# A change to a kernel

A Trainium2 kernel in Tile. Each change is traced through the code before it is run; then its result is given, and at the end why.

## The inputs

From the reference program:

~~~python
D_MODEL = 1024
BATCH = 1
SEQ = 1024
DEPTH = 2
CTX_LEN = 256
GRID_W = 64
MIX_WIDTH = D_MODEL
ATTN_HEADS = 4
ATTN_QK_DIM = 64
ATTN_V_DIM = 2 * ATTN_QK_DIM
Q_W = ATTN_HEADS * 2 * ATTN_QK_DIM
ATTN_WIDTH = ATTN_HEADS * ATTN_V_DIM
CONV_WIDTH = MIX_WIDTH - ATTN_WIDTH
CONV_GROUPS = 8
CONV_K = 3
K_OFF = Q_W
V_OFF = 2 * Q_W
B_OFF = V_OFF + ATTN_WIDTH
C_OFF = B_OFF + CONV_WIDTH
X_OFF = C_OFF + CONV_WIDTH
EVEN_IN = X_OFF + CONV_WIDTH
CHUNK = 128
CMLP_GROUPS = 4
CMLP_WIDTH = MIX_WIDTH
N_EXPERTS = 16
EXPERT_HIDDEN = D_MODEL
CAPACITY_FACTOR = 2
ROPE_THETA = 10000.0
NORM_EPS = 1e-6
Q_BLOCK = 128
N_EVEN = (DEPTH + 1) // 2
N_ODD = DEPTH // 2
kernel_name = "hybrid_diffattn_shortconv_chunkmlp_ecmoe_dit"
_first_inputs = setup_inputs
~~~

The reference program's inputs, by name, type and shape:

~~~text
x: float32 [1, 1024, 1024]
c: float32 [1, 1024]
ctx: float32 [1, 256, 1024]
c_ctx: float32 [1024]
w_mod: float32 [2, 1024, 6144]
b_mod: float32 [2, 6144]
norm1: float32 [2, 1024]
norm2: float32 [2, 1024]
even_w_in: float32 [1, 1024, 3072]
even_lambda: float32 [1, 4, 64]
even_subln: float32 [1, 128]
even_conv_w: float32 [1, 3, 512]
odd_w_in: float32 [1, 1024, 2048]
odd_v_norm: float32 [1, 1024]
odd_w_s: float32 [1, 4, 128, 128]
odd_b_s: float32 [1, 4, 128]
w_out: float32 [2, 1024, 1024]
w_router: float32 [2, 1024, 16]
w_gate: float32 [2, 16, 1024, 1024]
w_up: float32 [2, 16, 1024, 1024]
w_down: float32 [2, 16, 1024, 1024]
final_norm: float32 [1024]
~~~

## The kernel

This version passes the check below. Parts that the changes do not touch are left out, as marked.

~~~python
from contextlib import ExitStack
import concourse.bass as bass
import concourse.tile as tile
from concourse import mybir
F32 = mybir.dt.float32
F32R = mybir.dt.float32r
BF = mybir.dt.bfloat16
I32 = mybir.dt.int32
AF = mybir.ActivationFunctionType
OP = mybir.AluOpType
AX = mybir.AxisListType
PSUM = bass.MemoryType.PSUM
DRAM = bass.MemoryType.DRAM
P = 128
D = 1024
KC = 8
SEQ = 1024
NT = 8
CTX = 256
NCT = 2
HEADS = 4
NE = 16
CAP = 128
EPS = 1e-6
ARENA = 52 * 1024 - 64
SHAPES = {
    "sizes": (D, SEQ, CTX),
}
class Buf:
    def __init__(self, arena, off, words, ap):
        self.arena, self.off, self.words, self.ap = arena, off, words, ap
    def free(self):
        self.arena.release(self.off, self.words)
    def alias(self, shape, dt):
        return self.arena.view(self.off, shape, dt)
    def __getitem__(self, k):
        return self.ap[k]
class Arena:
    def __init__(self, nc, ctx, words):
        self.nc = nc
        self.base = (nc.sbuf_base + 63) // 64 * 64
        ctx.enter_context(nc.sbuf_tensor("arena", [P, words], F32))
        self.count = 0
        self.segs = [[0, words, 0]]
        self.clock = 0
        self.zone = {}
    def _find(self, words, lo, hi, at=False, pack=False):
        grid = min(words & -words, 1024)
        best = None
        segs = [[max(s, lo), min(s + n, hi), t] for s, n, t in self.segs if s < hi and s + n > lo]
        for i, (first, last, _) in enumerate(segs):
            for start in range(lo if at else (first + grid - 1) // grid * grid, last, grid):
# ... lines 53 to 62 left out
    def words(shape, dt):
        n = 1
        for s in shape:
            n *= s
        return n, ((n if dt != BF else (n + 1) // 2) + 15) // 16 * 16
    def room(self, shape, zone):
        return self._find(self.words(shape, F32)[1], *self.zone[zone]) is not None
    def alloc(self, shape, dt=F32, zone="work", at=None, pack=False):
        n, words = self.words(shape, dt)
        if zone == "work" and words <= 64:
            zone = "tiny"
        if at is not None:
            best = self._find(words, at, at + words, True)
        else:
            best = self._find(words, *self.zone[zone], pack=pack or zone in ("raw", "rows"))
        if best is None:
            raise RuntimeError(f"no room for {words} in {zone} {at} {self.zone.get(zone)}: {self.segs}")
        off = best[1]
        self._take(off, words)
        ap = self.view(off, shape, dt)
        return Buf(self, off, words, ap)
    def view(self, off, shape, dt):
        n, _ = self.words(shape, dt)
        self.count += 1
        t = self.nc.alloc_sbuf_tensor_at(f"buf{self.count}", [P, n], dt, offset=self.base + 4 * off)
        ap = t.ap()
        names = "abcd"[:len(shape)]
        if len(shape) > 1:
            ap = ap.rearrange(f"p ({' '.join(names)}) -> p {' '.join(names)}", **dict(zip(names, shape)))
        return ap
    def _take(self, off, words):
        out = []
        for s, n, t in self.segs:
            e = s + n
            if e <= off or s >= off + words:
                out.append([s, n, t])
                continue
            if s < off:
                out.append([s, off - s, t])
            if e > off + words:
                out.append([off + words, e - off - words, t])
        self.segs = out
    def release(self, off, words):
        self.clock += 1
        self.segs.append([off, words, self.clock])
        self.segs.sort()
class Net:
    def __init__(self, tc, ctx, a, out, manual=False):
# ... lines 111 to 113 left out
        ps = ctx.enter_context(tc.tile_pool(name="ps", bufs=1, space=PSUM))
        dr = ctx.enter_context(tc.tile_pool(name="dr", bufs=1, space=DRAM))
        self.A = Arena(self.nc, ctx, ARENA)
        self.PS = ps.tile([P, 8, 512], F32, name="psum")
        self.X = dr.tile([SEQ, D], F32, name="xbuf")
        self.H2 = dr.tile([SEQ, D], F32, name="h2buf")
        self.QD = dr.tile([NT, P, HEADS, 3, P], F32, name="qbuf")
        self.MD = dr.tile([NT, P, KC, 2, P], F32, name="mixbuf")
        self.MR = dr.tile([2, 4, D], F32, name="modrows")
        self.dbg = {}
    def bank(self, b, n=1):
        return self.PS[:, b:b + n, :].rearrange("p a b -> p (a b)")
    def split(self, hi, lo, src):
        self.nc.scalar.copy(hi, src)
        self.nc.vector.tensor_tensor(out=lo, in0=src, in1=hi.bitcast(F32), op=OP.subtract)
    def bcast_load(self, dst, src_row, n):
        self.nc.sync.dma_start(dst, bass.AP(tensor=src_row.tensor, offset=src_row.offset,
                                            ap=[[0, P], [1, n]]))
    def rsqrt(self, dst, ss, scale, n):
        nc, A = self.nc, self.A
# ... lines 134 to 144 left out
        for _ in range(3):
            if n == 1:
                nc.vector.scalar_tensor_tensor(t, dst, v, dst, op0=OP.mult, op1=OP.mult)
            else:
                nc.vector.tensor_tensor(out=t, in0=dst, in1=dst, op=OP.mult)
                nc.vector.tensor_tensor(out=t, in0=t, in1=v, op=OP.mult)
            nc.vector.scalar_tensor_tensor(dst, t, 1.5, dst, op0=OP.subtract, op1=OP.mult, reverse0=True)
        w.free()
    def constants(self):
        nc, A, a = self.nc, self.A, self.a
# ... lines 155 to 158 left out
        self.before = A.alloc([P], BF, zone="const")
        nc.vector.tensor_scalar(self.before.ap, ij.ap.bitcast(I32), 0.0, None, op0=OP.is_gt)
# ... lines 161 to 173 left out
        def put(r, n, ap):
            nc.sync.dma_start(rows[r:r + n, :], ap)
        put(0, 8, a["c"].rearrange("o (k p) -> (o k) p", p=P))
        put(8, 8, a["c_ctx"].rearrange("(k p) -> k p", p=P))
# ... lines 178 to 184 left out
        self.cols = A.alloc([P], zone="const")
        nc.scalar.copy(self.cols.ap, pt)
        rows.free()
        self.sc = A.alloc([2, KC], zone="const")
# ... lines 189 to 200 left out
        self.neglam = A.alloc([1], zone="const")
        nc.vector.tensor_tensor(out=self.neglam.ap, in0=e2[:, 1:2], in1=e2[:, 0:1], op=OP.subtract)
        nc.vector.tensor_scalar(self.neglam.ap, self.neglam.ap, -0.2, None, op0=OP.add)
        for b in (lam, pr, s2, e2):
            b.free()
    def first_mods(self):
        nc, A, a = self.nc, self.A, self.a
        acc = A.alloc([2 * D])
        rows = self.PS[0:1, 4:8, :]
        for k in range(KC):
            w = A.alloc([2 * D], zone="big")
            nc.sync.dma_start(w.ap, a["w_mod"][0, k * P:(k + 1) * P, 0:2 * D])
            if k == 0:
                nc.vector.tensor_scalar(acc.ap, w.ap, self.sc[:, 0, k:k + 1], None, op0=OP.mult)
# ... lines 215 to 222 left out
        row = A.alloc([2 * D])
        nc.scalar.copy(row[0:1, :], rows)
        pc = self.bank(3)[:, :16]
        for j in range(16):
# ... lines 227 to 229 left out
    def feature_cols(self, l, s, acc, bank=2):
        pc = self.bank(bank)[:, :16]
        for j in range(16):
            self.nc.tensor.matmul(pc[:, j:j + 1], acc[:, j * P:(j + 1) * P], self.onec.ap, start=True, stop=True)
        acc.free()
        self.finish_cols(l, s, pc)
    def finish_cols(self, l, s, pc):
        nc, A = self.nc, self.A
        m = A.alloc([16])
        nc.vector.tensor_tensor(out=m.ap, in0=pc, in1=self.cols[:, 48 + 16 * l:64 + 16 * l], op=OP.add)
        sh, sc = A.alloc([KC], zone="const"), A.alloc([KC], zone="const")
        nc.vector.tensor_copy(sh.ap, m[:, 0:8])
        nc.vector.scalar_tensor_tensor(sc.ap, m[:, 8:16], 1.0, self.cols[:, 16 + 8 * l:24 + 8 * l],
                                       op0=OP.add, op1=OP.mult)
        self.shift[l, s], self.scale[l, s] = sh, sc
        m.free()
    def late_mods(self, passes):
        nc, A, a = self.nc, self.A, self.a
        steps = [(l, c0, k, c) for l, c0 in passes for k in range(KC) for c in (0, D)]
        tiles, accs = {}, {}
        def fetch(i):
            if i >= len(steps):
                return
            l, c0, k, c = steps[i]
            w = A.alloc([D])
            nc.sync.dma_start(w.ap, a["w_mod"][l, k * P:(k + 1) * P, c0 + c:c0 + c + D])
            tiles[i] = w
        for i in range(2):
            fetch(i)
        for i, (l, c0, k, c) in enumerate(steps):
            if k == 0 and c == 0:
                acc = A.alloc([2 * D])
                if c0:
                    nc.vector.memset(acc.ap, 0.0)
                    nc.sync.dma_start(acc[0:1, :], a["b_mod"][l:l + 1, c0:c0 + 2 * D])
            fetch(i + 2)
            w = tiles.pop(i)
            if c0 == 0 and k == 0:
                nc.vector.tensor_scalar(acc[:, c:c + D], w.ap, self.sc[:, 0, k:k + 1], None, op0=OP.mult)
            else:
                nc.vector.scalar_tensor_tensor(acc[:, c:c + D], w.ap, self.sc[:, 0, k:k + 1], acc[:, c:c + D],
                                               op0=OP.mult, op1=OP.add)
            w.free()
            yield
            if k < KC - 1 or c == 0:
                continue
            if c0:
                for j in range(4):
                    pr = self.bank(7)[0:1, :]
                    nc.tensor.matmul(pr, self.onec.ap, acc[:, j * 512:(j + 1) * 512], start=True, stop=True)
                    row = A.alloc([512])
                    cols = slice((j % 2) * 512, (j % 2 + 1) * 512)
                    if c0 == 4 * D and j < 2:
                        g = A.alloc([512])
                        nc.sync.dma_start(g[0:1, :], a["norm2"][l:l + 1, cols])
                        nc.vector.scalar_tensor_tensor(row[0:1, :], pr, 1.0, g[0:1, :], op0=OP.add, op1=OP.mult)
                        g.free()
                    else:
                        nc.scalar.copy(row[0:1, :], pr)
                    nc.gpsimd.dma_start(self.MR[l:l + 1, (c0 - 2 * D) // D + j // 2, cols], row[0:1, :])
                    row.free()
                    yield
                acc.free()
            else:
                self.feature_cols(l, 0, acc, 7)
                yield
    def xn_tile(self, src, dst, banks):
        nc, A = self.nc, self.A
        x = A.alloc([D])
        nc.sync.dma_start(x.ap, src)
        sq = A.alloc([D])
        st = A.alloc([2])
        nc.scalar.activation(sq.ap, x.ap, AF.Square, accum_out=st[:, 0:1])
        self.rsqrt(st[:, 1:2], st[:, 0:1], 1.0 / D, 1)
        nc.vector.tensor_scalar(sq.ap, x.ap, st[:, 1:2], None, op0=OP.mult)
        pt = self.bank(banks, 2).rearrange("p (k n) -> p k n", k=KC)
        for k in range(KC):
            nc.tensor.transpose(pt[:, k, :], sq[:, k * P:(k + 1) * P], self.ident.ap)
        nc.scalar.copy(dst, pt)
        for b in (x, sq, st):
            b.free()
    def modulate(self, hi, lo, xn, scale, shift, n):
        nc, A = self.nc, self.A
        for k in range(KC):
            t = A.alloc([n])
            nc.scalar.activation(hi[:, k], xn[:, k], AF.Identity, bias=shift[:, k:k + 1], scale=scale[:, k:k + 1])
            nc.vector.tensor_scalar(t.ap, xn[:, k], scale[:, k:k + 1], shift[:, k:k + 1], op0=OP.mult, op1=OP.add)
            nc.vector.tensor_tensor(out=lo[:, k], in0=t.ap, in1=hi[:, k].bitcast(F32), op=OP.subtract)
            t.free()
    def conv_weights(self, cc):
        nc, A, a = self.nc, self.A, self.a
        w = {}
        for name, off in (("c", 2048), ("x", 2560), ("b", 1536)):
            raw = A.alloc([KC, P], zone="big")
            nc.sync.dma_start(raw.ap, a["even_w_in"][0].rearrange("(k p) n -> p k n", p=P)
                              [:, :, off + cc * P:off + (cc + 1) * P])
            hi, lo = A.alloc([KC, P], F32R, zone="big"), A.alloc([KC, P], F32R, zone="big")
            self.split(hi.ap, lo.ap, raw.ap)
            raw.free()
            w[name] = (hi, lo)
        return w
    def fmm(self, out, w, hT, n0, n):
        nc = self.nc
        (wh, wl), (hh, hl) = w, hT
        for k in range(KC):
            r = slice(n0, n0 + n)
            nc.tensor.matmul(out, wl[:, k, :], hh[:, k, r], start=(k == 0), stop=False)
            nc.tensor.matmul(out, wh[:, k, :], hl[:, k, r], start=False, stop=False)
            nc.tensor.matmul(out, wh[:, k, :], hh[:, k, r], start=False, stop=(k == KC - 1))
    def conv(self, cc, w, step):
        nc, A = self.nc, self.A
        bk = {"c": 0, "x": 2, "b": 4}
        for name in ("c", "x", "b"):
            for blk in range(2):
                self.fmm(self.bank(bk[name] + blk), w[name], self.hT, blk * 512, 512)
                step()
        gc = A.alloc([SEQ])
        nc.scalar.copy(gc.ap, self.bank(0, 2))
        u = A.alloc([SEQ])
        nc.vector.tensor_tensor(out=u.ap, in0=self.bank(2, 2), in1=gc.ap, op=OP.mult)
        y = gc
        cw = [self.cols[:, 32 + 4 * i + cc:33 + 4 * i + cc] for i in range(3)]
        nc.vector.tensor_scalar(y.ap, u.ap, cw[1], None, op0=OP.mult)
        nc.vector.scalar_tensor_tensor(y[:, 1:], u[:, :-1], cw[0], y[:, 1:], op0=OP.mult, op1=OP.add)
        nc.vector.scalar_tensor_tensor(y[:, :-1], u[:, 1:], cw[2], y[:, :-1], op0=OP.mult, op1=OP.add)
        nc.vector.tensor_tensor(out=y.ap, in0=self.bank(4, 2), in1=y.ap, op=OP.mult)
        m = A.alloc([2, SEQ], F32R)
        self.split(m[:, 0], m[:, 1], y.ap)
        for i in range(2):
            nc.gpsimd.dma_start(self.MD[:, :, HEADS + cc, i, :].rearrange("t p n -> p t n"),
                                m[:, i].bitcast(F32).rearrange("p (t n) -> p t n", t=NT))
        for b in (gc, u, m):
            b.free()
        for hi, lo in w.values():
            hi.free()
            lo.free()
    def head_weights(self, off, zone="big"):
        nc, A, a = self.nc, self.A, self.a
        raw = A.alloc([KC, P], zone=zone)
        nc.sync.dma_start(raw.ap, a["even_w_in"][0].rearrange("(k p) n -> p k n", p=P)[:, :, off:off + P])
        hi, lo = A.alloc([KC, P], F32R, zone=zone), A.alloc([KC, P], F32R, zone=zone)
        self.split(hi.ap, lo.ap, raw.ap)
        raw.free()
        return hi, lo
    def rope(self, dst, src, blk, scale):
        nc, A = self.nc, self.A
        r = slice(blk * 512, (blk + 1) * 512)
        kf = A.alloc([512])
        rot = A.alloc([512])
        nc.scalar.activation(kf.ap, src, AF.Copy, scale=scale)
        nc.vector.stream_shuffle(rot.ap, kf.ap, [(i + 16) % 32 for i in range(32)])
        nc.vector.tensor_tensor(out=rot.ap, in0=rot.ap, in1=self.sin[:, r], op=OP.mult)
        nc.vector.tensor_tensor(out=kf.ap, in0=kf.ap, in1=self.cos[:, r], op=OP.mult)
        nc.vector.tensor_tensor(out=dst, in0=kf.ap, in1=rot.ap, op=OP.add)
        kf.free()
        rot.free()
    def q_pass(self, h, w, step):
        nc, A = self.nc, self.A
        for blk in range(2):
            b = self.bank(2 * (h % 2) + blk)
            self.fmm(b, w, self.hT, blk * 512, 512)
            q = A.alloc([512])
            self.rope(q.ap, b, blk, 0.125)
            o = A.alloc([4, 3, P], F32R)
            q4 = q.ap.rearrange("p (t n) -> p t n", t=4)
            for m in range(2):
                s, d = slice(64 * m, 64 * m + 64), slice(64 - 64 * m, 128 - 64 * m)
                nc.scalar.copy(o[s, :, m, :], q4[s])
                nc.scalar.copy(o[d, :, m, :], q4[s])
                nc.vector.tensor_tensor(out=o[s, :, 2, :], in0=q4[s], in1=o[s, :, m, :].bitcast(F32), op=OP.subtract)
            nc.gpsimd.dma_start(self.QD[blk * 4:blk * 4 + 4, :, h].rearrange("t p i n -> p t i n"), o.ap.bitcast(F32))
            q.free()
            o.free()
            step()
        for x in w:
            x.free()
    def v_pass(self, w):
        nc = self.nc
        wh, wl = w
        for t in range(NT + NCT):
            hh, hl = self.hT if t < NT else self.cT
            r = slice((t % NT) * P, (t % NT + 1) * P)
            b = self.bank(4 + t % 2)
            for k in range(KC):
                nc.tensor.matmul(b, hl[:, k, r], wh[:, k, :], start=(k == 0), stop=False)
                nc.tensor.matmul(b, hh[:, k, r], wl[:, k, :], start=False, stop=False)
                nc.tensor.matmul(b, hh[:, k, r], wh[:, k, :], start=False, stop=(k == KC - 1))
            nc.scalar.copy(self.V[:, t, :], b)
    def k_pass(self, h, w):
        nc, A = self.nc, self.A
        kr = A.alloc([SEQ + CTX])
        for blk in range(2):
            b = self.bank(2 * (h % 2) + blk)
            self.fmm(b, w, self.hT, blk * 512, 512)
            self.rope(kr[:, blk * 512:(blk + 1) * 512], b, blk, 1.0)
        b = self.bank(4 + h % 2)[:, :CTX]
        self.fmm(b, w, self.cT, 0, CTX)
        nc.scalar.copy(kr[:, SEQ:], b)
        for m in range(2):
            s, d = slice(64 * m, 64 * m + 64), slice(64 - 64 * m, 128 - 64 * m)
            kt = self.kT[:, h, m, :]
            nc.scalar.copy(kt[s], kr[s, :])
            nc.vector.tensor_tensor(out=kt[d], in0=kr[s, :], in1=kt[s].bitcast(F32), op=OP.subtract)
        kr.free()
        for x in w:
            x.free()
    def layer0_mix(self):
        nc, A, a = self.nc, self.A, self.a
        A.zone["big"], A.zone["work"] = (20480, 38400), (38400, 49152)
        hh, hl = A.alloc([KC, SEQ], F32R, at=0), A.alloc([KC, SEQ], F32R, at=8192)
        ch, cl = A.alloc([KC, CTX], F32R, at=16384), A.alloc([KC, CTX], F32R, at=18432)
        self.cos, self.sin = A.alloc([SEQ], at=49152), A.alloc([SEQ], at=50176)
        self.hT, self.cT = (hh, hl), (ch, cl)
        xn_t, xn_c = hl.alias([KC, SEQ], F32), cl.alias([KC, CTX], F32)
        def xn(t):
            self.xn_tile(a["x"][0, t * P:(t + 1) * P, :], xn_t[:, :, t * P:(t + 1) * P], 0)
        self.first_mods()
        for t in range(4):
            xn(t)
        w = self.conv_weights(0)
        for t in range(4, 8):
            xn(t)
        for b in range(2):
            r = slice(b * 512, (b + 1) * 512)
            self.modulate(hh[:, :, r], hl[:, :, r], xn_t[:, :, r], self.scale[0, 0], self.shift[0, 0], 512)
        nc.sync.dma_start(self.cos.ap, a["rope_cos"])
        nc.sync.dma_start(self.sin.ap, a["rope_sin"])
        mods = self.late_mods(((0, 2 * D), (0, 4 * D), (1, 0)))
        def step(n):
            for _ in range(n):
                next(mods, None)
        for cc in range(4):
            wn = self.conv_weights(cc + 1) if cc < 3 else None
            self.conv(cc, w, lambda: step(2))
            w = wn
        self.V = A.alloc([NT + NCT, 512], at=20480)
        A.zone["big"] = (30720, 38400)
        qw = [self.head_weights(0)]
        for h in range(HEADS):
            if h < 3:
                qw.append(self.head_weights((h + 1) * P))
            self.q_pass(h, qw[h], lambda: step(1))
        for _ in mods:
            pass
        for t in range(NCT):
            self.xn_tile(a["ctx"][0, t * P:(t + 1) * P, :], xn_c[:, :, t * P:(t + 1) * P], 6)
        self.modulate(ch.ap, cl.ap, xn_c, self.scale[0, 1], self.shift[0, 1], CTX)
        A.zone["big"], A.zone["work"], A.zone["raw"] = (30720, 38912), (46080, 49152), (38912, 40960)
        vw = self.convert_block(*self.load_block(a["even_w_in"][0], 1024, 4))
        A.zone["big"] = (40960, 46080)
        kw = [self.head_weights(512)]
        self.v_pass(vw)
        for x in vw:
            x.free()
        self.kT = A.alloc([HEADS, 2, SEQ + CTX], F32R, at=30720)
        for h in range(HEADS):
            if h < 3:
                kw.append(self.head_weights(512 + (h + 1) * P))
            self.k_pass(h, kw[h])
        for b in (hh, hl, ch, cl, self.cos, self.sin):
            b.free()
    def load_block(self, src, c0, nraw, zone="raw"):
        kk = KC // nraw
        raws = []
        def load(i):
            raw = self.A.alloc([kk, 512], zone=zone)
            self.nc.sync.dma_start(raw.ap, src.rearrange("(k p) n -> p k n", p=P)[:, i * kk:(i + 1) * kk, c0:c0 + 512])
            raws.append(raw)
        return load, raws, nraw
    def convert_block(self, load, raws, nraw):
        A = self.A
        hi, lo = (A.alloc([KC, 512], F32R, zone="big", pack=True) for _ in range(2))
        kk = KC // nraw
        for i in range(nraw):
            while len(raws) <= i:
                load(len(raws))
            self.split(hi[:, i * kk:(i + 1) * kk], lo[:, i * kk:(i + 1) * kk], raws[i].ap)
            raws[i].free()
        return hi, lo
    def attention(self):
        nc, A, a = self.nc, self.A, self.a
        NK = SEQ + CTX
        A.zone["work"], A.zone["raw"] = (0, 20480), (40960, 49152)
        blocks = [self.load_block(a["w_out"][0], 512 * n, 2) for n in range(2)]
        for load, _, n in blocks:
            for i in range(n):
                load(i)
        KB = ((0, 512), (512, 512), (1024, 256))
        units = [(t, h) for t in range(NT) for h in range(HEADS)]
        qts, st, osb = {}, {}, {}
        def load_q(t):
            q = A.alloc([HEADS, 3, P], F32R)
            nc.sync.dma_start(q.ap.bitcast(F32), self.QD[t])
            qts[t] = q
        def scores(u):
            t, h = units[u]
            if h == 0:
                if t + 1 < NT:
                    load_q(t + 1)
                st[t] = A.alloc([4, 4])
                osb[t] = A.alloc([HEADS, P])
            q = qts[t]
            p = A.alloc([2, NK])
            sm = A.alloc([4, 2])
            for m in range(2):
                S = self.bank(3 * m, 3)
                s = slice(64 * m, 64 * m + 64)
                for c0, n in KB:
                    nc.tensor.matmul(S[:, c0:c0 + n], q[:, h, m, :], self.kT[:, h, m, c0:c0 + n],
                                     start=True, stop=False)
                    nc.tensor.matmul(S[:, c0:c0 + n], q[s, h, 2, :], self.kT[s, h, m, c0:c0 + n],
                                     start=False, stop=True)
            for m in range(2):
                S = self.bank(3 * m, 3)[:, :NK]
                nc.vector.tensor_reduce(out=sm[:, 0, m:m + 1], in_=S, axis=AX.X, op=OP.max, negate=True)
                nc.scalar.activation(p[:, m], S, AF.Exp, bias=sm[:, 0, m:m + 1], accum_out=sm[:, 1, m:m + 1])
            return p, sm
        def values(u, p, sm):
            t, h = units[u]
            nc.vector.reciprocal(sm[:, 2, :], sm[:, 1, :])
            nc.vector.tensor_copy(st[t][:, 0, h:h + 1], sm[:, 2, 0:1])
            nc.vector.tensor_scalar(sm[:, 3, 0:1], sm[:, 1, 0:1], sm[:, 2, 1:2], self.neglam.ap,
                                    op0=OP.mult, op1=OP.mult)
            nc.vector.scalar_tensor_tensor(p[:, 0], p[:, 1], sm[:, 3, 0:1], p[:, 0], op0=OP.mult, op1=OP.add)
            sm.free()
            aT = A.alloc([10, P])
            for g, n in ((0, 4), (4, 4), (8, 2)):
                b = self.bank(6 + (g // 4) % 2).rearrange("p (j n) -> p j n", n=P)[:, :n, :]
                for j in range(n):
                    nc.tensor.transpose(b[:, j, :], p[:, 0, (g + j) * P:(g + j + 1) * P], self.ident.ap)
                nc.scalar.copy(aT[:, g:g + n], b)
            p.free()
            o = self.bank(7)[:, :P]
            for j in range(10):
                r = slice(h * P, (h + 1) * P)
                nc.tensor.matmul(o, aT[:, j], self.V[:, j, r], start=(j == 0), stop=(j == 9))
            aT.free()
            nc.scalar.copy(osb[t][:, h, :], o)
            sq = A.alloc([P])
            nc.scalar.activation(sq.ap, o, AF.Square, accum_out=st[t][:, 1, h:h + 1])
            sq.free()
            if h == 0 and t:
                finish(t - 1)
        def finish(t):
            s, o = st[t], osb[t]
            nc.vector.tensor_tensor(out=s[:, 1], in0=s[:, 1], in1=s[:, 0], op=OP.mult)
            nc.vector.tensor_tensor(out=s[:, 1], in0=s[:, 1], in1=s[:, 0], op=OP.mult)
            self.rsqrt(s[:, 2], s[:, 1], 1.0 / P, 4)
            nc.vector.tensor_tensor(out=s[:, 2], in0=s[:, 2], in1=s[:, 0], op=OP.mult)
            for h in range(HEADS):
                nc.vector.tensor_scalar(o[:, h], o[:, h], s[:, 2, h:h + 1], None, op0=OP.mult)
            b = self.bank(6).rearrange("p (j n) -> p j n", n=P)
            for h in range(HEADS):
                nc.tensor.transpose(b[:, h, :], o[:, h, :], self.ident.ap)
            y = A.alloc([HEADS, P])
            nc.vector.tensor_scalar(y.ap, b, self.subln.ap, None, op0=OP.mult)
            m = A.alloc([HEADS, 2, P], F32R)
            self.split(m[:, :, 0, :], m[:, :, 1, :], y.ap)
            nc.gpsimd.dma_start(self.MD[t, :, 0:HEADS], m.ap.bitcast(F32))
            for x in (y, m, s, o, qts[t]):
                x.free()
        load_q(0)
        prev = None
        for u in range(len(units)):
            p = scores(u)
            if prev is not None:
                values(u - 1, *prev)
            prev = p
        values(len(units) - 1, *prev)
        finish(NT - 1)
        self.V.free()
        self.kT.free()
        A.zone["big"], A.zone["work"], A.zone["ring"] = (20480, 36864), (0, 11264), (11264, 20480)
        A.zone["rows"] = (36864, 40960)
        return [self.convert_block(*b) for b in blocks]
    def project(self, l, mix, resid, w, dbg=None):
        nc, A, a = self.nc, self.A, self.a
        g1, sh2, a2 = (A.alloc([D], zone="rows") for _ in range(3))
        for i, b in ((0, g1), (1, sh2), (2, a2)):
            self.bcast_load(b.ap, self.MR[l, i], D)
        wr = A.alloc([KC, NE], zone="rows")
        nc.sync.dma_start(wr.ap, a["w_router"][l].rearrange("(k p) n -> p k n", p=P))
        self.probs = A.alloc([NT, NE], zone="const")
        pl = self.bank(6)[:, :NT * NE].rearrange("p (t n) -> p t n", t=NT)
        def router(t, h2):
            pt = self.bank(4, 2).rearrange("p (k n) -> p k n", k=KC)
            for k in range(KC):
                nc.tensor.transpose(pt[:, k, :], h2[:, k * P:(k + 1) * P], self.ident.ap)
            hT = A.alloc([KC, P])
            nc.scalar.copy(hT.ap, pt)
            for k in range(KC):
                nc.tensor.matmul(pl[:, t, :], hT[:, k, :], wr[:, k, :], start=(k == 0), stop=(k == KC - 1))
            nc.scalar.copy(self.probs[:, t, :], pl[:, t, :])
            hT.free()
            h2.free()
        prev = None
        for t in range(NT):
            self.pump()
            mh, ml, done = mix(t)
            x = A.alloc([D])
            nc.sync.dma_start(x.ap, resid(t))
            b = 2 * (t % 2)
            for k in range(KC):
                for n in range(2):
                    wh, wl = w[n]
                    o = self.bank(b + n)
                    nc.tensor.matmul(o, ml[:, k], wh[:, k], start=(k == 0), stop=False)
                    nc.tensor.matmul(o, mh[:, k], wh[:, k], start=False, stop=False)
                    nc.tensor.matmul(o, mh[:, k], wl[:, k], start=False, stop=(k == KC - 1))
            done()
            if prev is not None:
                router(*prev)
            y = A.alloc([D])
            nc.vector.tensor_tensor(out=y.ap, in0=self.bank(b, 2), in1=g1.ap, op=OP.mult)
            nc.vector.tensor_tensor(out=x.ap, in0=x.ap, in1=y.ap, op=OP.add)
            nc.gpsimd.dma_start(self.X[t * P:(t + 1) * P, :], x.ap)
            st = A.alloc([2])
            nc.scalar.activation(y.ap, x.ap, AF.Square, accum_out=st[:, 0:1])
            self.rsqrt(st[:, 1:2], st[:, 0:1], 1.0 / D, 1)
            h2 = A.alloc([D])
            nc.vector.scalar_tensor_tensor(h2.ap, x.ap, st[:, 1:2], a2.ap, op0=OP.mult, op1=OP.mult)
            nc.vector.tensor_tensor(out=h2.ap, in0=h2.ap, in1=sh2.ap, op=OP.add)
            nc.gpsimd.dma_start(self.H2[t * P:(t + 1) * P, :], h2.ap)
            prev = (t, h2)
            for z in (x, y, st):
                z.free()
        router(*prev)
        for b in (g1, sh2, a2, wr):
            b.free()
        for pair in w:
            for x in pair:
                x.free()
    def merge(self, lanes, src, last):
        nc, A = self.nc, self.A
        up = A.alloc([P])
        nc.vector.tensor_copy(up[0:lanes, :], src[lanes:2 * lanes, :])
        x = A.alloc([P])
        nc.vector.tensor_tensor(out=x[0:lanes, :], in0=src[0:lanes, :], in1=up[0:lanes, ::-1], op=OP.max)
        up.free()
        src.free()
        if last:
            return x
        d = 64
        while d:
            y = A.alloc([P])
            xv = x[0:lanes, :].rearrange("p (g s d) -> p g s d", s=2, d=d)
            yv = y[0:lanes, :].rearrange("p (g s d) -> p g s d", s=2, d=d)
            nc.vector.tensor_tensor(out=yv[:, :, 0], in0=xv[:, :, 0], in1=xv[:, :, 1], op=OP.max)
            nc.vector.tensor_tensor(out=yv[:, :, 1], in0=xv[:, :, 0], in1=xv[:, :, 1], op=OP.min)
            x.free()
            x = y
            d //= 2
        return x
    def route(self):
        nc, A = self.nc, self.A
        pr = self.probs
        mx = A.alloc([NT])
        bc = lambda b: b[:, :, None].to_broadcast([P, NT, NE])
        nc.vector.tensor_reduce(out=mx.ap, in_=pr.ap, axis=AX.X, op=OP.max)
        nc.vector.tensor_tensor(out=pr.ap, in0=pr.ap, in1=bc(mx), op=OP.subtract)
        nc.scalar.activation(pr.ap, pr.ap, AF.Exp)
        nc.vector.tensor_reduce(out=mx.ap, in_=pr.ap, axis=AX.X, op=OP.add)
        nc.vector.reciprocal(mx.ap, mx.ap)
        nc.vector.tensor_tensor(out=pr.ap, in0=pr.ap, in1=bc(mx), op=OP.mult)
        mx.free()
        flat = pr.ap.rearrange("p t n -> p (t n)")
        pt = self.bank(7)[:, :P]
        nc.tensor.transpose(pt, flat, self.ident.ap)
        src = A.alloc([P])
        nc.vector.tensor_copy(src.ap, pt)
        srt = A.alloc([P])
        for r in range(16):
            s = srt[:, r * 8:(r + 1) * 8]
            nc.vector.max(s, src.ap)
            if r < 15:
                nc.vector.match_replace(out=src.ap, in_to_replace=s, in_values=src.ap, imm_value=-1.0)
        src.free()
        x = self.merge(64, srt, False)
        x = self.merge(32, x, False)
        up = A.alloc([P])
        sh = A.alloc([P])
        nc.vector.tensor_copy(up[0:32, :], x[0:32, :])
        nc.vector.stream_shuffle(sh[0:32, :], up[0:32, :], [(i + 16) % 32 for i in range(32)])
        nc.vector.tensor_tensor(out=up[0:16, :], in0=x[0:16, :], in1=sh[0:16, ::-1], op=OP.max)
        thr = A.alloc([1])
        nc.vector.tensor_reduce(out=thr[0:16, :], in_=up[0:16, :], axis=AX.X, op=OP.min)
        x.free()
        sh.free()
        up.free()
        pb = self.bank(7)[:, :NE]
        nc.tensor.transpose(pb, thr[0:16, :].to_broadcast([NE, P]), self.ident[0:NE, 0:NE])
        tb = A.alloc([NE])
        nc.vector.tensor_copy(tb.ap, pb)
        thr.free()
        tbb = tb[:, None, :].to_broadcast([P, NT, NE])
        ge = A.alloc([2, NT, NE], BF)
        nc.vector.tensor_tensor(out=ge[:, 0], in0=pr.ap, in1=tbb, op=OP.is_gt)
        nc.vector.tensor_tensor(out=ge[:, 1], in0=pr.ap, in1=tbb, op=OP.is_equal)
        tb.free()
        acc = A.alloc([2, NT + 1, NE], BF)
        nc.vector.memset(acc[:, :, 0], 0.0)
        for t in range(NT):
            nc.vector.tensor_tensor(out=acc[:, :, t + 1], in0=acc[:, :, t], in1=ge[:, :, t], op=OP.add)
        pc = self.bank(7)[:, :256].rearrange("p (i n) -> p i n", i=2)
        pn = self.bank(6)[:, :16]
        for i in range(2):
            nc.tensor.matmul(pc[:, i], self.before.ap, ge[:, i].rearrange("p t n -> p (t n)"), start=True, stop=False)
            nc.tensor.matmul(pc[:, i], self.ones.ap, acc[:, i, 0:NT].rearrange("p t n -> p (t n)"),
                             start=False, stop=True)
        nc.tensor.matmul(pn, self.ones.ap, acc[:, 0, NT], start=True, stop=True)
        need = A.alloc([NE])
        nc.vector.tensor_scalar(need.ap, pn, -1.0, float(CAP), op0=OP.mult, op1=OP.add)
        w = A.alloc([2, NT, NE])
        nb = need[:, None, :].to_broadcast([P, NT, NE])
        ce = pc[:, 1].rearrange("p (t n) -> p t n", t=NT)
        cg = pc[:, 0].rearrange("p (t n) -> p t n", t=NT)
        nc.vector.tensor_tensor(out=w[:, 0], in0=ce, in1=nb, op=OP.is_lt)
        nc.vector.tensor_tensor(out=w[:, 0], in0=w[:, 0], in1=ge[:, 1], op=OP.mult)
        nc.vector.tensor_tensor(out=w[:, 0], in0=w[:, 0], in1=ge[:, 0], op=OP.add)
        nc.vector.tensor_tensor(out=w[:, 1], in0=ce, in1=nb, op=OP.min)
        nc.vector.tensor_tensor(out=w[:, 1], in0=cg, in1=w[:, 1], op=OP.add)
        nc.vector.scalar_tensor_tensor(w[:, 1], w[:, 1], 1.0, w[:, 0], op0=OP.add, op1=OP.mult)
        self.slot = A.alloc([NT, NE], zone="const")
        nc.vector.tensor_scalar(self.slot.ap, w[:, 1], -1.0, None, op0=OP.add)
        for b in (w, need, ge, acc):
            b.free()
        self.aux = A.alloc([NT, NE, 6], BF, zone="const")
# ... lines 757 to 761 left out
        nc.vector.tensor_copy(x[:, :, :, 2], pr.ap)
        nc.vector.tensor_tensor(out=r.ap, in0=pr.ap, in1=x[:, :, :, 2], op=OP.subtract)
        nc.vector.tensor_copy(x[:, :, :, 3], r.ap)
        nc.vector.tensor_tensor(out=r.ap, in0=r.ap, in1=x[:, :, :, 3], op=OP.subtract)
        nc.vector.tensor_copy(x[:, :, :, 4], r.ap)
        r.free()
    def start_stream(self, l):
        nc, A, a = self.nc, self.A, self.a
# ... lines 770 to 778 left out
        def pump():
            while stream and A.room([2, D], "ring"):
                e, m, i = stream.pop(0)
                raw = A.alloc([2, D], zone="ring")
                nc.sync.dma_start(raw.ap, a[m][l, e, i * 256:(i + 1) * 256, :].rearrange("(j p) n -> p j n", p=P))
                raws[e, m, i] = raw
        self.pump = pump
    def moe(self, l):
        nc, A, a = self.nc, self.A, self.a
# ... lines 788 to 790 left out
        G, XT, H = {}, {}, {}
# ... lines 792 to 810 left out
        def to_cols(src):
            hi, lo = A.alloc([KC, P], F32R), A.alloc([KC, P], F32R)
            for g in range(2):
                b = self.bank(6 + g).rearrange("p (j n) -> p j n", n=P)
                for j in range(4):
                    k = 4 * g + j
                    nc.tensor.transpose(b[:, j, :], src[:, k * P:(k + 1) * P], self.ident.ap)
                self.split(hi[:, 4 * g:4 * g + 4], lo[:, 4 * g:4 * g + 4], b)
            return hi, lo
        def product(e, m, x, banks, mid=None):
            xh, xl = x
            for i in range(4):
                pump()
                raw = raws.pop((e, m, i))
                hi, lo = A.alloc([2, D], F32R, zone="big"), A.alloc([2, D], F32R, zone="big")
                self.split(hi.ap, lo.ap, raw.ap)
                raw.free()
                for j in range(2):
                    k = 2 * i + j
                    for st, wt, first, last in ((xl, hi, k == 0, False), (xh, hi, False, False),
                                                (xh, lo, False, k == KC - 1)):
                        for n in range(2):
                            nc.tensor.matmul(self.bank(banks + n), st[:, k], wt[:, j, n * 512:(n + 1) * 512],
                                             start=first, stop=last)
                hi.free()
                lo.free()
                if i == 1 and mid:
                    mid()
        def gate(e, mid=None):
            product(e, "w_gate", XT[e], 4, mid)
            s = A.alloc([D])
            nc.scalar.activation(s.ap, self.bank(4, 2), AF.Silu)
            H[e] = s
        def up(e, mid=None):
            product(e, "w_up", XT[e], 2, mid)
            s = H[e]
            nc.vector.scalar_tensor_tensor(s.ap, s.ap, G[e][1].ap, self.bank(2, 2), op0=OP.mult, op1=OP.mult)
            for b in XT.pop(e):
                b.free()
        def turn(e):
            s = H[e]
            H[e] = to_cols(s.ap)
            s.free()
        def down(e):
            product(e, "w_down", H[e], 0)
            for b in H.pop(e):
                b.free()
            xg, val, idx = G.pop(e)
            y = A.alloc([D])
            nc.vector.tensor_tensor(out=y.ap, in0=self.bank(0, 2), in1=g2.ap, op=OP.mult)
            nc.gpsimd.indirect_dma_start(out=self.X,
                                         out_offset=bass.IndirectOffsetOnAxis(ap=idx.ap.bitcast(I32)[:, :1], axis=0),
                                         in_=y.ap, in_offset=None, compute_op=OP.add)
            for b in (y, val, idx):
                b.free()
        def cols(e):
            XT[e] = to_cols(G[e][0].ap)
            G[e][0].free()
        def ahead(e):
            def f():
                if e < NE:
                    cols(e)
                if e + 1 < NE:
                    prep(e + 1)
            return f
# ... lines 876 to 881 left out
            def nxt(e=e):
                if e + 2 < NE:
                    prep(e + 2)
                if e + 1 < NE:
                    cols(e + 1)
# ... lines 887 to 894 left out
    def layer1_mix(self):
        nc, A, a = self.nc, self.A, self.a
        hh, hl = A.alloc([KC, SEQ], F32R, at=0), A.alloc([KC, SEQ], F32R, at=8192)
        A.zone["big"], A.zone["work"], A.zone["raw"] = (16384, 32768), (43008, 51200), (40960, 43008)
        def block(src, c0):
            return self.convert_block(*self.load_block(src, c0, 4))
        xn_t = hl.alias([KC, SEQ], F32)
        win = a["odd_w_in"][0]
        w = block(win, D)
        for t in range(NT):
            self.xn_tile(self.X[t * P:(t + 1) * P, :], xn_t[:, :, t * P:(t + 1) * P], 2 * (t % 2))
            if t % 4 == 3:
                r = slice((t - 3) * P, (t + 1) * P)
                self.modulate(hh[:, :, r], hl[:, :, r], xn_t[:, :, r], self.scale[1, 0],
                              self.shift[1, 0], 512)
        vn = A.alloc([D])
        self.bcast_load(vn.ap, a["odd_v_norm"], D)
        ws = A.alloc([4, P])
        nc.sync.dma_start(ws.ap, a["odd_w_s"][0].rearrange("g i j -> i g j"))
        bs = A.alloc([P])
        nc.sync.dma_start(bs[0:4, :], a["odd_b_s"][0])
        wsT = A.alloc([2, 4, P], F32R)
        pt = self.bank(7).rearrange("p (g n) -> p g n", n=P)
# ... lines 918 to 921 left out
        nc.tensor.transpose(pt[:, 0, 0:4], bs[0:4, :], self.ident[0:4, 0:4])
        nc.scalar.copy(bsT.ap, pt[:, 0, 0:4])
        ws.free()
        bs.free()
        V = A.alloc([NT, D], at=32768)
        def tok(t, w, b):
            wh, wl = w
            r = slice(t * P, (t + 1) * P)
            for k in range(KC):
                nc.tensor.matmul(b, hl[:, k, r], wh[:, k, :], start=(k == 0), stop=False)
                nc.tensor.matmul(b, hh[:, k, r], wl[:, k, :], start=False, stop=False)
                nc.tensor.matmul(b, hh[:, k, r], wh[:, k, :], start=False, stop=(k == KC - 1))
        def spatial(t, vh, vl):
            o = self.bank(4, 2)
            for g in range(4):
                r = slice(g * 256, (g + 1) * 256)
                nc.tensor.matmul(o[:, r], wsT[:, 1, g], vh[:, r], start=True, stop=False)
                nc.tensor.matmul(o[:, r], wsT[:, 0, g], vl[:, r], start=False, stop=False)
                nc.tensor.matmul(o[:, r], wsT[:, 0, g], vh[:, r], start=False, stop=True)
                nc.scalar.activation(V[:, t, r], o[:, r], AF.Identity, bias=bsT[:, g:g + 1])
            vh.free()
            vl.free()
        n = 0
        prev = None
        for half in range(2):
            wn = block(win, D + 512) if half == 0 else block(win, 0)
            for t in range(NT):
                b = self.bank(n % 4)
                n += 1
                tok(t, w, b)
                r = slice(half * 512, (half + 1) * 512)
                nc.scalar.activation(V[:, t, r], b, AF.Gelu)
                if half == 1:
# ... lines 955 to 970 left out
        def turn(t):
            b = self.bank(4, 2).rearrange("p (k n) -> p k n", k=KC)
            for k in range(KC):
                nc.tensor.transpose(b[:, k, :], V[:, t, k * P:(k + 1) * P], self.ident.ap)
            r = slice(t * P, (t + 1) * P)
            self.split(hh[:, :, r], hl[:, :, r], b)
        prev2 = None
        for half in range(2):
# ... lines 979 to 986 left out
            for t in range(NT):
                b = self.bank(n % 4)
                n += 1
                tok(t, w, b)
                r = slice(half * 512, (half + 1) * 512)
                u = A.alloc([512])
                nc.scalar.activation(u.ap, b, AF.Gelu)
# ... lines 994 to 1008 left out
    def final(self):
        nc, A, a = self.nc, self.A, self.a
        fn = A.alloc([D])
        self.bcast_load(fn.ap, a["final_norm"], D)
        for t in range(NT):
            x = A.alloc([D])
            nc.sync.dma_start(x.ap, self.X[t * P:(t + 1) * P, :])
            sq, st = A.alloc([D]), A.alloc([2])
            nc.scalar.activation(sq.ap, x.ap, AF.Square, accum_out=st[:, 0:1])
            self.rsqrt(st[:, 1:2], st[:, 0:1], 1.0 / D, 1)
            nc.vector.scalar_tensor_tensor(x.ap, x.ap, st[:, 1:2], fn.ap, op0=OP.mult, op1=OP.mult)
            nc.sync.dma_start(self.out[0, t * P:(t + 1) * P, :], x.ap)
            for b in (x, sq, st):
                b.free()
        fn.free()
    def run(self):
        nc, A, a = self.nc, self.A, self.a
        A.zone.update(const=(51200, 52736), tiny=(52736, ARENA), work=(38400, 49152))
# ... lines 1027 to 1029 left out
        def mix0(t):
            m = A.alloc([KC, 2, P], F32R)
            nc.sync.dma_start(m.ap.bitcast(F32), self.MD[t])
            return m[:, :, 0], m[:, :, 1], m.free
        self.start_stream(0)
# ... lines 1035 to 1039 left out
        def mix1(t):
            r = slice(t * P, (t + 1) * P)
            return hh[:, :, r], hl[:, :, r], lambda: None
        A.zone["rows"], A.zone["ring"], A.zone["work"] = (32768, 36864), (36864, 45056), (45056, 51200)
# ... lines 1044 to 1051 left out
_INS = ["x", "c", "ctx", "c_ctx", "w_mod", "b_mod", "norm1", "norm2", "even_w_in", "even_lambda", "even_subln",
        "even_conv_w", "odd_w_in", "odd_v_norm", "odd_w_s", "odd_b_s", "w_out", "w_router", "w_gate", "w_up",
        "w_down", "final_norm"]
def _rope_tables():
    import numpy as np
    inv = np.float32(1.0) / (np.float32(10000.0) ** (np.arange(0, 32, 2, dtype=np.float32) / np.float32(32)))
    pos = np.arange(SEQ)
    ang_r = (pos // 64).astype(np.float32)[:, None] * inv
    ang_c = (pos % 64).astype(np.float32)[:, None] * inv
    ang = np.concatenate([ang_r, ang_r, ang_c, ang_c], axis=-1)
    sign = np.where((np.arange(64) % 32) < 16, -1.0, 1.0).astype(np.float32)
    cos = np.cos(ang.astype(np.float64)).astype(np.float32)
    sin = np.sin(ang.astype(np.float64)).astype(np.float32) * sign
    two = lambda z: np.ascontiguousarray(np.concatenate([z, z], axis=1).T)
    return two(cos), two(sin)
def kernel(**inputs):
# ... lines 1068 to 1075 left out
    for name, v in arrays.items():
        args[name] = nc.dram_tensor(f"in_{name}_dram", v.shape, mybir.dt.from_np(v.dtype), kind="ExternalInput").ap()
        feed[f"in_{name}_dram"] = v
    out = nc.dram_tensor("out_0_dram", (1, SEQ, D), F32, kind="ExternalOutput").ap()
# ... lines 1080 to 1085 left out
~~~

## The check

Each version is built for the chip and then run in the instruction-level simulator with its race detector on. The run must end, and the outputs must be finite and agree with the reference within bounds. A version can fail by a data race, a semaphore race, a deadlock, NaN or inf, wrong values, a read of memory that it has not written, or a refusal by the build. The simulator fills memory that was never written with NaN and refuses most reads of bytes that still belong to an earlier tile. Tile gives a tile its slot at its first write; tiles of one tag take their slots in the order in which the code first writes them, while other ready work may be reordered; a deadlock over slots is found when the kernel is built. The race detector takes semaphore waits and drains, with what follows from them, as order. Queue order serves between TensorE's matmuls and transposes, except in the row-tile case below; on another engine it does not order a compute instruction's write after an earlier compute instruction's read, whatever the distance. It also counts as data races, when nothing orders them, two engines on one PSUM bank and 32-partition quadrant, reads included; two matmuls from different row tiles of one tiling mode into one bank and quadrant; and two Pool instructions in which different Q7 cores both read or both write the same 16 partitions, the cores being counted from each operand's start partition. A wait on an engine's compute instruction covers its earlier compute instructions. Most reads of SBUF or PSUM bytes last written under another tensor's name are refused, padding included.

## Change 1, to the kernel above

~~~diff
--- before.py
+++ after.py
@@ -514,7 +514,7 @@
         for load, _, n in blocks:
             for i in range(n):
                 load(i)
-        KB = ((0, 512), (512, 512), (1024, 256))
+        KB = (((0, 512), (512, 512), (1024, 256)), ((0, 256), (256, 512), (768, 512)))
         units = [(t, h) for t in range(NT) for h in range(HEADS)]
         qts, st, osb = {}, {}, {}
         def load_q(t):
@@ -532,15 +532,15 @@
             p = A.alloc([2, NK])
             sm = A.alloc([4, 2])
             for m in range(2):
-                S = self.bank(3 * m, 3)
+                S = self.bank(0, 5)[:, m * NK:(m + 1) * NK]
                 s = slice(64 * m, 64 * m + 64)
-                for c0, n in KB:
+                for c0, n in KB[m]:
                     nc.tensor.matmul(S[:, c0:c0 + n], q[:, h, m, :], self.kT[:, h, m, c0:c0 + n],
                                      start=True, stop=False)
                     nc.tensor.matmul(S[:, c0:c0 + n], q[s, h, 2, :], self.kT[s, h, m, c0:c0 + n],
                                      start=False, stop=True)
             for m in range(2):
-                S = self.bank(3 * m, 3)[:, :NK]
+                S = self.bank(0, 5)[:, m * NK:(m + 1) * NK]
                 nc.vector.tensor_reduce(out=sm[:, 0, m:m + 1], in_=S, axis=AX.X, op=OP.max, negate=True)
                 nc.scalar.activation(p[:, m], S, AF.Exp, bias=sm[:, 0, m:m + 1], accum_out=sm[:, 1, m:m + 1])
             return p, sm
@@ -554,12 +554,12 @@
             sm.free()
             aT = A.alloc([10, P])
             for g, n in ((0, 4), (4, 4), (8, 2)):
-                b = self.bank(6 + (g // 4) % 2).rearrange("p (j n) -> p j n", n=P)[:, :n, :]
+                b = self.bank(5 + (g // 4) % 2).rearrange("p (j n) -> p j n", n=P)[:, :n, :]
                 for j in range(n):
                     nc.tensor.transpose(b[:, j, :], p[:, 0, (g + j) * P:(g + j + 1) * P], self.ident.ap)
                 nc.scalar.copy(aT[:, g:g + n], b)
             p.free()
-            o = self.bank(7)[:, :P]
+            o = self.bank(6 + (u % 2))[:, :P]
             for j in range(10):
                 r = slice(h * P, (h + 1) * P)
                 nc.tensor.matmul(o, aT[:, j], self.V[:, j, r], start=(j == 0), stop=(j == 9))
@@ -578,7 +578,7 @@
             nc.vector.tensor_tensor(out=s[:, 2], in0=s[:, 2], in1=s[:, 0], op=OP.mult)
             for h in range(HEADS):
                 nc.vector.tensor_scalar(o[:, h], o[:, h], s[:, 2, h:h + 1], None, op0=OP.mult)
-            b = self.bank(6).rearrange("p (j n) -> p j n", n=P)
+            b = self.bank(7).rearrange("p (j n) -> p j n", n=P)
             for h in range(HEADS):
                 nc.tensor.transpose(b[:, h, :], o[:, h, :], self.ident.ap)
             y = A.alloc([HEADS, P])
~~~

### Trace

1. The hunks, all in `attention`.
- Hunk 1: `KB` becomes one block list per `m`; m=1 gets (0,256), (256,512), (768,512).
- Hunk 2: `S` becomes columns `m*NK:(m+1)*NK` of banks 0 to 4, for the matmuls and for the reduce and Exp. Before, it was banks 0-2 and 3-5.
- Hunk 3a: the transposes of `p` move from banks 6,7,6 to banks 5,6,5.
- Hunk 3b: `o` moves from bank 7 to bank `6 + u % 2`.
- Hunk 4: the transposes in `finish` move from bank 6 to bank 7.
No SBUF buffer, instruction count or dtype changes. Every access stays inside the one tile `self.PS`, shape [128, 8, 512] fp32.

2. Does a matmul output cross a bank? `self.bank(0, 5)` is 2560 columns and NK = 1280, so 2·NK = 2560 fits exactly.
- m=0: columns 0-511 (bank 0), 512-1023 (bank 1), 1024-1279 (lower half of bank 2).
- m=1, base 1280: (0,256) gives 1280-1535 (upper half of bank 2). (256,512) gives 1536-2047 (bank 3, since 1536 = 3·512). (768,512) gives 2048-2559 (bank 4).
Each output lies in one bank with n ≤ 512. The key ranges for m=1 are 0-255, 256-767 and 768-1279, and `c0:c0 + n` indexes `S` and `self.kT` alike. All 1280 columns are written before the reduce reads them.

3. Do two accumulation groups in bank 2 spoil each other? The TensorE order for one unit is:
- A: `q[:, h, 0, :]`, columns 1024-1279, start=True.
- B: `q[s, h, 2, :]` with s = 0:64, same columns, start=False, stop=True.
- C: `q[:, h, 1, :]`, columns 1280-1535, start=True.
- D: `q[s, h, 2, :]` with s = 64:128, same columns as C, start=False.
The Trainium skill, PSUM — Partial Sum Buffer, states that a first matmul clears the written-bits of the whole bank but not the data. C clears the bits of columns 1024-1279 after B, the last write of that group. No matmul adds there until the next unit's A, which has start=True. D adds onto columns whose bits C just set. The sums are right if the order A, B, C, D holds.

4. Which row tiles write bank 2? A and C contract over 128 partitions and use the whole array. B has `q[0:64]` and `self.kT[0:64]`, a 64-row operand starting at partition 0. D has `q[64:128]` and `self.kT[64:128]`, a 64-row operand starting at partition 64. The Trainium skill, TensorE: Matmul & The Clock Gate, states that the row tile position follows the start partition of the operands. So B is row tile 0 and D is row tile 64, of the same 64-row tiling mode. Both write 128 output partitions, so all four quadrants of bank 2. In the passing layout `self.bank(3 * m, 3)` sent row tile 0 to banks 0-2 and row tile 64 to banks 3-5, so no bank had both. Bank 2 now has both.

5. Does anything order D after B? Both are TensorE instructions. Tile gives two TensorE instructions queue order only, and the check does not accept queue order across row tiles. Disjoint columns do not help, since the rule is per bank and quadrant. The only instruction between them is C. A wait on C or D would close the race only if it came from something that followed B.
- C's operands are `q` (the DMA in `load_q`) and `self.kT` (written in `k_pass`). Neither follows B.
- C's bank dependency is on earlier readers of bank 2, the previous unit's reduce and Exp. These precede A as well.
- This unit's reduce and Exp are traced in the second `for m in range(2)` loop, after all twelve matmuls. They wait on D, not the reverse.
At u = 0 (t=0, h=0), B is matmul 6 and D is matmul 8 of the unit, with no drain and no semaphore round trip between them. Does C, a full-array matmul, act as a fence? The check names waits and drains as order and counts two matmuls from different row tiles of one mode into one bank and quadrant as a race. It gives no role to an intervening matmul of another mode. B and D are unordered writes to bank 2.

6. The same pair across units. D of unit u precedes B of unit u+1. A of unit u+1 must wait for the Exp of unit u that read bank 2, and that Exp followed D through the reduce. That direction is closed by waits. The pair inside a unit recurs in all 32 units, from u=0 through u=15 (t=3, h=3) to u=31 (t=7, h=3).

7. The readers on bank 2. The m=0 Exp on ScalarE reads banks 0-2 and the m=1 `tensor_reduce` on VectorE reads banks 2-4. Two engines on one bank is a conflict even for reads. Tile serialises any same-bank pair of two engines within one tensor, and `self.PS` is one tensor. The m=1 reduce therefore waits for the m=0 Exp, which costs overlap and not correctness. Each instruction has one PSUM input, on an engine allowed to read PSUM.

8. Banks 5, 6 and 7 in `values`. For g = 0, 4, 8, `(g // 4) % 2` is 0, 1, 0, giving banks 5, 6, 5. Bank 5 no longer holds scores.
- Even u (0, 16, 30): `o` is bank 6, columns 0-127. The g=4 transposes fill bank 6, and `nc.scalar.copy(aT[:, g:g + n], b)` empties it. The first `o` matmul is traced after that copy, so it waits for it across engines. It has `start=(j == 0)`, which resets the bits.
- The g=8 transposes go to bank 5, so they do not disturb the open group.
- Odd u (1, 15, 31): `o` is bank 7.
In both cases `nc.scalar.copy(osb[t][:, h, :], o)` and the Square are traced before the next unit's transposes into bank 6, which wait for them. All these matmuls and transposes use 128 rows, so no second row tile enters banks 5 to 7.

9. `finish` in bank 7. It is called at `h == 0 and t`, so at u = 4, 8, ..., 28, all even, when `o` sits in bank 6. The last bank 7 `o` (u−1) was copied out earlier in trace order. The four transposes fill columns 0-511 and the VectorE `tensor_scalar(y.ap, b, ...)` reads them. The `o` matmuls of u+1 then wait for that read. The final `finish(NT - 1)` follows u=31, whose `o` in bank 7 is read by two ScalarE instructions that the transposes wait on. Every byte read is written first.

10. Weighing. Bank bounds, written-bits, coverage and the moves among banks 5 to 7 all close. The open item is step 5: B (rows 0-63) and D (rows 64-127) write bank 2 with only queue order between them. It is structural, independent of schedule, and met in the first unit of `attention`. The remaining doubts are whether the detector lets C separate the pair, and whether the build notices the pair first; the printed lines show no such check. The forecast is a data race on PSUM bank 2.

Verdict before the run: it fails with a data race (chance of passing: 14 in 100).

### Result

The version failed with a data race.

~~~text
PsumBankConflict: PSUM bank conflict (core 0): PE WRITE(psum_60) and the earlier PE WRITE(psum_60) both use PSUM bank 2, partitions 0-31, and nothing orders them: the earlier instruction is PE instruction #1471 and engine PE is only synchronized with PE instructions through #1441. PSUM collision: two Tensor Engine matmuls from different row tiles (stationary operands at SBUF partitions 0 and 64, tiling mode 64x128) write the same PSUM bank quadrant (partitions 0-127 and 0-127) without ordering. The PE array runs different row tiles of one tiling mode concurrently; on trn2 this is NRT error 1004 (PSUM_COLLISION) at 4 or more fp32 columns per matmul and silently wrong sums at 1-2 columns.
Prior Instruction I-2502 :  PE Matmult out=[dt.float32@psum_60_set+1024:[[4096, 128], [1, 256]]] in=[dt.float32r@buf271_2094_set+1024:[[10240, 64], [1, 256]], dt.float32r@buf305_2489_set+256:[[1536, 64], [1, 128]]] start_tensor_calc=False stop_tensor_calc=True tile_size=(64, 128) tile_position=(0, 0) 
Current Instruction I-2504 :  PE Matmult out=[dt.float32@psum_60_set+1280:[[4096, 128], [1, 256]]] in=[dt.float32r@buf271_2094_set+656640:[[10240, 64], [1, 256]], dt.float32r@buf305_2489_set+98560:[[1536, 64], [1, 128]]] start_tensor_calc=False stop_tensor_calc=True tile_size=(64, 128) tile_position=(64, 0)  update:S[PE_49]+=8
~~~

## Trying a fix

Steps 4 and 5 found it: I-2502, tile_position (0, 0), psum_60_set+1024, is B; I-2504, tile_position (64, 0), psum_60_set+1280, is D. PE is synchronized only through #1441, before #1471. Repair can order D after B; reading m=0 before C is traced supplies that.

~~~diff
--- before.py
+++ after.py
@@ -540,6 +540,4 @@
                     nc.tensor.matmul(S[:, c0:c0 + n], q[s, h, 2, :], self.kT[s, h, m, c0:c0 + n],
                                      start=False, stop=True)
-            for m in range(2):
-                S = self.bank(0, 5)[:, m * NK:(m + 1) * NK]
                 nc.vector.tensor_reduce(out=sm[:, 0, m:m + 1], in_=S, axis=AX.X, op=OP.max, negate=True)
                 nc.scalar.activation(p[:, m], S, AF.Exp, bias=sm[:, 0, m:m + 1], accum_out=sm[:, 1, m:m + 1])
~~~

The m=0 reduce and Exp now stand before C. They wait for B, and C waits for them on bank 2, so D follows B through a wait. The next unit's A still waits for the m=1 readers. Columns, buffers and written-bits stay as traced, and no wait forms a cycle. The remaining risk is a second fault in banks 5 to 7 that the first one hid, or an Exp wait that Tile leaves out; both look small. Chance of passing: 92 in 100.

The patched version passed the check.

The run confirms that waits now order row tile 64 after row tile 0 on bank 2; the patched version was not run on a chip. The patch cures the fault, with the five-bank layout kept. In the traced order it gives up the overlap of the m=0 reduce and Exp with the m=1 matmuls, since C comes first of the m=1 blocks and those into banks 3 and 4 stand behind it. Tracing C's block last, with the m=0 readers still before it, would put those matmuls ahead of the wait; no run tested it. Without the moved readers it would leave D unordered after B.

## Why change 1 failed

The rule is in the message and in the Trainium skill, PSUM — Partial Sum Buffer: different row tiles of one tiling mode need synchronisation per bank and quadrant. Before the change, `self.bank(3 * m, 3)` gave each row tile its own banks.

On a chip, overlapping 256-column writes would raise error 1004. Whether the full-array matmul between them prevents the overlap was not run.

The trace in hindsight. The forecast was right. Steps 4 and 5 decided it, and matmuls 6 and 8 of a unit match the message's ids, which lie two apart. One clause of step 8 is too wide: for odd u the copy and the Square read bank 7, so the next unit's bank 6 transposes do not wait for them by bank; the next writer of bank 7 does. The conclusion of step 8 is not touched.

The result settles both doubts of step 10: the detector does not take C as a fence, and the build did not refuse the pair. "Met in the first unit" is likely: the offset 656640 = 64·10240 + 1280 gives h=0, m=1, c0=0, but the message does not give t. Step 7 rested on Tile serialising engines on one bank. The patched version rests on the same rule, since C must wait for the m=0 readers of bank 2, and it passed in the simulator.

To carry over. When a change packs two PSUM regions into a shared bank, list the operand start partition and row count of every matmul writing that bank. Two matmuls from different row tiles of one tiling mode, such as 64-row matmuls from partitions 0 and 64, need separate banks or output quadrants, one common row tile, or a real wait or an explicit drain between them. The check asks this even with disjoint columns and a full-array matmul between them.
